# Intra-chunk score stage of the HGRN mixer: new order of the K/Q blocks, 32-wide column tiles, a compact near-diagonal tile, head-major scores, and retuned fill rates

A Trainium2 kernel in Tile, reviewed for correctness before it was run.

## The reference

~~~python
import jax, jax.numpy as jnp
from jax import lax
import numpy as np
D_MODEL = 1024
BATCH = 1
SEQ = 1024
DEPTH = 1
MIX_WIDTH = D_MODEL
HGRN_WIDTH = MIX_WIDTH // 2
HGRN_HEADS = 4
HGRN_HEAD_DIM = HGRN_WIDTH // HGRN_HEADS
CONV_WIDTH = MIX_WIDTH - HGRN_WIDTH
CONV_GROUPS = 8
CONV_K = 3
FFN_CONV_K = 3
D_FF = 2816
CHUNK = 64
EPS = 1e-6
IN_COLS = 4 * HGRN_WIDTH + 3 * CONV_WIDTH
kernel_name = "hgrn2_shortconv_parallel_hybrid"
def rmsnorm(x, g):
    xf = x.astype(jnp.float32)
    y = xf * lax.rsqrt(jnp.mean(xf * xf, axis=-1, keepdims=True) + EPS)
    return (y * g.astype(jnp.float32)).astype(x.dtype)
def causal_dwconv(x, w):
    k = w.shape[0]
    c = x.shape[-1]
    return lax.conv_general_dilated(
        x, w[:, None, :].astype(x.dtype), window_strides=(1,), padding=[(k - 1, 0)],
        dimension_numbers=("NWC", "WIO", "NWC"), feature_group_count=c)
def to_chunks(t):
    b, t_len, _ = t.shape
    t = t.reshape(b, t_len // CHUNK, CHUNK, HGRN_HEADS, HGRN_HEAD_DIM)
    return t.transpose(1, 0, 3, 2, 4)
def from_chunks(t):
    n, b, h, c, d = t.shape
    return t.transpose(1, 0, 3, 2, 4).reshape(b, n * c, h * d)
def hgrn2_chunkwise(q, k, v, log_f):
    bsz = q.shape[0]
    causal = jnp.tril(jnp.ones((CHUNK, CHUNK), dtype=bool))
    def step(state, inp):
        qc, kc, vc, gc = inp
        b = jnp.cumsum(gc, axis=-2)
        diff = b[..., :, None, :] - b[..., None, :, :]
        decay = jnp.exp(jnp.where(causal[:, :, None], diff, -jnp.inf))
        scores = jnp.einsum('bhtk,bhsk,bhtsk->bhts', qc, kc, decay)
        o = (jnp.einsum('bhts,bhsv->bhtv', scores, vc)
             + jnp.einsum('bhtk,bhkv->bhtv', qc * jnp.exp(b), state))
        b_last = b[..., -1:, :]
        state = (jnp.exp(b_last[..., 0, :])[..., None] * state
                 + jnp.einsum('bhsk,bhsv->bhkv', kc * jnp.exp(b_last - b), vc))
        return state, o
    s0 = jnp.zeros((bsz, HGRN_HEADS, HGRN_HEAD_DIM, HGRN_HEAD_DIM), jnp.float32)
    _, o = lax.scan(step, s0, (to_chunks(q), to_chunks(k), to_chunks(v), to_chunks(log_f)))
    return from_chunks(o)
def hgrn2_mixer(q_pre, f_pre, i_pre, g_pre, lb, norm_g):
    dt = q_pre.dtype
    fp = f_pre.astype(jnp.float32)
    lbf = lb.astype(jnp.float32)
    q = jax.nn.silu(q_pre.astype(jnp.float32)) * (HGRN_HEAD_DIM ** -0.5)
    log_f = jnp.logaddexp(jnp.log(lbf), jnp.log1p(-lbf) + jax.nn.log_sigmoid(fp))
    k = (1.0 - lbf) * jax.nn.sigmoid(-fp)
    v = i_pre.astype(jnp.float32)
    o = hgrn2_chunkwise(q, k, v, log_f)
    bsz, t_len, _ = o.shape
    oh = o.reshape(bsz, t_len, HGRN_HEADS, HGRN_HEAD_DIM)
    oh = oh * lax.rsqrt(jnp.mean(oh * oh, axis=-1, keepdims=True) + EPS)
    o = oh.reshape(bsz, t_len, HGRN_WIDTH) * norm_g.astype(jnp.float32)
    return (o * jax.nn.silu(g_pre.astype(jnp.float32))).astype(dt)
def setup_inputs(seed: int = 0) -> dict:
    key = jax.random.key(seed)
    ks = jax.random.split(key, 14)
    f32 = jnp.float32
    def gain(k, shape):
        return 1.0 + 0.05 * jax.random.normal(k, shape, f32)
    return {
        "x": jax.random.normal(ks[0], (BATCH, SEQ, D_MODEL), f32),
        "lb_param": jax.random.normal(ks[1], (DEPTH, HGRN_WIDTH), f32),
        "w_in": jax.random.normal(ks[2], (DEPTH, D_MODEL, IN_COLS), f32) * D_MODEL ** -0.5,
        "w_out": jax.random.normal(ks[3], (DEPTH, MIX_WIDTH, D_MODEL), f32) * MIX_WIDTH ** -0.5,
        "conv_w": jax.random.normal(ks[4], (DEPTH, CONV_K, CONV_WIDTH), f32) * CONV_K ** -0.5,
        "ffn_w_up": jax.random.normal(ks[5], (DEPTH, D_MODEL, 2 * D_FF), f32) * D_MODEL ** -0.5,
        "ffn_conv_w": jax.random.normal(ks[6], (DEPTH, FFN_CONV_K, 2 * D_FF), f32) * FFN_CONV_K ** -0.5,
        "ffn_w_down": jax.random.normal(ks[7], (DEPTH, D_FF, D_MODEL), f32) * D_FF ** -0.5,
        "hgrn_norm_g": gain(ks[8], (DEPTH, HGRN_WIDTH)),
        "pre_mix_g": gain(ks[9], (DEPTH, D_MODEL)),
        "post_mix_g": gain(ks[10], (DEPTH, D_MODEL)),
        "pre_ffn_g": gain(ks[11], (DEPTH, D_MODEL)),
        "post_ffn_g": gain(ks[12], (DEPTH, D_MODEL)),
    }
def reference(x, lb_param, w_in, w_out, conv_w, ffn_w_up, ffn_conv_w, ffn_w_down,
              hgrn_norm_g, pre_mix_g, post_mix_g, pre_ffn_g, post_ffn_g):
    lb_all = jnp.cumsum(jax.nn.softmax(lb_param.astype(jnp.float32), axis=0), axis=0)
    lb_all = lb_all - lb_all[0:1]
    split_pts = [HGRN_WIDTH * j for j in range(1, 5)] + [4 * HGRN_WIDTH + CONV_WIDTH * j for j in range(1, 3)]
    for l in range(DEPTH):
        h = rmsnorm(x, pre_mix_g[l])
        z = jnp.einsum('btd,dc->btc', h, w_in[l])
        q_p, f_p, i_p, g_p, gate_b, gate_c, conv_h = jnp.split(z, split_pts, axis=-1)
        mix_a = hgrn2_mixer(q_p, f_p, i_p, g_p, lb_all[l], hgrn_norm_g[l])
        mix_b = gate_b * causal_dwconv(gate_c * conv_h, conv_w[l])
        mix = jnp.einsum('btc,cd->btd', jnp.concatenate([mix_a, mix_b], axis=-1), w_out[l])
        x = x + rmsnorm(mix, post_mix_g[l])
        h = rmsnorm(x, pre_ffn_g[l])
        u = causal_dwconv(jnp.einsum('btd,df->btf', h, ffn_w_up[l]), ffn_conv_w[l])
        gate, val = jnp.split(u, 2, axis=-1)
        y = jnp.einsum('btf,fd->btd', jax.nn.silu(gate) * val, ffn_w_down[l])
        x = x + rmsnorm(y, post_ffn_g[l])
    return x
_drawn_inputs = setup_inputs
def setup_inputs(seed=0):
    import zlib
    import numpy as np
    out = dict(_drawn_inputs(seed))
    spreads = {}
    factors = {'hgrn_norm_g': 2.737}
    for name, (base, spread) in spreads.items():
        noise = np.random.default_rng([zlib.crc32(name.encode()), seed]).standard_normal(out[name].shape)
        drawn = base * np.exp(spread * noise) if base else spread * noise
        out[name] = __import__('jax').numpy.asarray(drawn.astype(out[name].dtype))
    for name, factor in factors.items():
        out[name] = (out[name] * factor).astype(out[name].dtype)
    return out
~~~

## The kernel before

This version passed the check below.

Parts that the change does not touch are left out, as marked.

~~~python
from collections import deque
from contextlib import ExitStack, nullcontext
import numpy as np
import concourse.bass as bass
import concourse.tile as tile
from concourse import mybir
from concourse._compat import with_exitstack
F32 = mybir.dt.float32
F32R = mybir.dt.float32r
I32 = mybir.dt.int32
U8 = mybir.dt.uint8
AF = mybir.ActivationFunctionType
ALU = mybir.AluOpType
P = 128
D = 1024
T = 1024
TH = 512
NH = 2
KD = D // P
H = 4
C = 128
NC_H = TH // C
FF = 2816
NF = FF // P
NG = NF // 2
KH = KD // 2
EPS = 1e-6
LEVELS = (1, 2, 4, 8, 16, 32, 64)
X = 8 * C
LINE = 64
WARM = 9
V_LB, V_HG, V_PRE, V_PREF, V_CONV, V_FCONV = 0, 4, 8, 16, 24, 36
V_N = V_FCONV + 3 * 2 * NF
G = 2
GH = G * H
W = C // 2
N_MASK = C + W * (len(LEVELS) - 1)
@with_exitstack
def decoder_kernel(ctx: ExitStack, tc: tile.TileContext, x, xT, w_sq, w_cv, w_out, w_up, w_dn,
                   vecs, post_g, ident_d, masks_d, out):
    nc = tc.nc
    PSUM = bass.MemoryType.PSUM
    cp = ctx.enter_context(tc.tile_pool(name="const", bufs=1))
    scope1, scope_m, scope_z, scope2 = ExitStack(), ExitStack(), ExitStack(), ExitStack()
    rp = ctx.enter_context(tc.tile_pool(name="side", bufs=1, side="right"))
    hp = ctx.enter_context(tc.tile_pool(name="halves", bufs=1))
    zp = scope1.enter_context(tc.tile_pool(name="z", bufs=1))
    wp = scope1.enter_context(tc.tile_pool(name="w", bufs=3))
    mp = scope_m.enter_context(tc.tile_pool(name="rows", bufs=1, side="right"))
    zh = scope_z.enter_context(tc.tile_pool(name="z_early", bufs=1, side="right"))
    ap = scope2.enter_context(tc.tile_pool(name="act", bufs=1, side="right"))
    dp = ctx.enter_context(tc.tile_pool(name="scratch", bufs=1, space=bass.MemoryType.DRAM))
    scope_ps = ExitStack()
    ps_mm = scope_ps.enter_context(tc.tile_pool(name="ps_mm", bufs=4, space=PSUM))
    ps_ax = scope_ps.enter_context(tc.tile_pool(name="ps_ax", bufs=4, space=PSUM))
    vec = cp.tile([P, V_N + LINE // 4], F32, name="vec")
    side = rp.tile([P, LINE // 2], F32, name="side")
    neg, warm = side[:, :KH], side[:, KH : KH + 1]
    ones = cp.tile([P, P], F32, name="ones")
    ident = cp.tile([P, P], F32, name="ident")
    m_diag = zp.tile([P, C], U8, name="m_diag")
    m_lev = zp.tile([P, len(LEVELS) - 1, 2, W // 2, GH], U8, name="m_lev")
    conv_halo = zp.tile([P, 4, 2], F32, name="conv_halo")
    x00 = ap.tile([P, TH], F32, tag="x", bufs=4, name="xT0_0")
    nc.sync.dma_start(x00[:], xT[0, :, 0, :])
    nc.scalar.dma_start(vec[:, :V_N], vecs)
    nc.vector.memset(ones[:], 1.0)
    nc.scalar.activation(warm, ones[:, 0:1], AF.Exp)
    ones_r = zp.tile([P, P], F32R, name="ones_r")
    nc.vector.tensor_copy(ones_r[:], ones[:])
    pw = ps_ax.tile([P, P], F32, tag="ax", name="pw")
    for _ in range(WARM):
        nc.tensor.matmul(pw[:], ones[:], ones[:], start=True, stop=True)
    x1_d = dp.tile([NH, NC_H, P, D], F32, name="x1_d")
    a1_d = dp.tile([P, KD, TH], F32, name="a1_d")
    s_d = dp.tile([P, 7, NG, TH], F32, name="s_d")
    f_d = dp.tile([NF, P, 2, TH], F32, name="f_d")
    def vcol(i):
        return vec[:, i : i + 1]
    def cv(name, dt=F32, shape=(P, TH)):
        return ap.tile(list(shape), dt, tag="cv", bufs=5, name=name)
    def hslot(name):
        return hp.tile([P, TH], F32R, tag="h", bufs=16, name=name)
    def mslot(name):
        return mp.tile([P, D], F32, tag="m", bufs=4, name=name)
    def xslot(name):
        return ap.tile([P, TH], F32, tag="x", bufs=4, name=name)
    smalls = [mp]
    def small(name, n=4):
        return smalls[0].tile([P, n], F32, tag="small", bufs=24, name=name)
    def aux(name, shape=(P, TH)):
        return ps_ax.tile(list(shape), F32, tag="ax", name=name)
    def post_gain(i, pool):
        t = pool.tile([P, D], F32, tag="pg", bufs=1, name=f"pg{i}")
        nc.sync.dma_start(t[:], post_g[i].partition_broadcast(P))
        return t
    def split(src, hi, lo):
        nc.scalar.copy(hi, src)
        nc.vector.tensor_tensor(lo, src, hi.bitcast(F32), ALU.subtract)
    front = []
    def load_w(src, shape, name, pieces=1, queue=None, gains=None):
        raw = wp.tile(list(shape), F32, tag="wraw", bufs=3, name=f"r_{name}")
        hi = wp.tile(list(shape), F32R, tag="whi", name=f"h_{name}")
        lo = wp.tile(list(shape), F32R, tag="wlo", name=f"l_{name}")
# ... lines 105 to 122 left out
        return hi, lo
    def rstd(ssq, n, name, more=None):
        w = ssq.shape[1]
        t = small(f"rt_{name}", 2 * w)
# ... lines 127 to 143 left out
    def tick(n=1):
        for _ in range(n):
            if fill:
                fill.popleft()()
    def mm3_fm(ps, whi, wlo, ahi, alo, first, last, more=False):
        nc.tensor.matmul(ps, whi, ahi, start=first, stop=False, skip_group_check=more)
        nc.tensor.matmul(ps, whi, alo, start=False, stop=False, skip_group_check=more)
        return nc.tensor.matmul(ps, wlo, ahi, start=False, stop=last, skip_group_check=more)
    def mm3_tm(ps, ahi, alo, whi, wlo, first, last, more=False):
        nc.tensor.matmul(ps, ahi, whi, start=first, stop=False, skip_group_check=more)
        nc.tensor.matmul(ps, ahi, wlo, start=False, stop=False, skip_group_check=more)
        return nc.tensor.matmul(ps, alo, whi, start=False, stop=last, skip_group_check=more)
    def gemm_tile(src, act, name):
        whi, wlo = load_w(src, (P, KD, P), name)
        ps = ps_mm.tile([P, TH], F32, tag="mm", name=f"p_{name}")
# ... lines 159 to 161 left out
    def gemm_quad(src, act, name, token_major, groups, order=None, pieces=1, rate=1, hooks=None, queue=None,
                  gains=None, banks=None, between=None):
        order = order or list(range(len(act)))
        pss = [] if banks else [ps_mm.tile([P, TH], F32, tag="mm", name=f"p_{name}_{j}") for j in range(4)]
        ws, i0 = {}, 0
        for gi, n in enumerate(groups):
# ... lines 168 to 172 left out
            for j in range(4):
                if len(pss) <= j:
                    pss.append(banks(f"p_{name}_{j}"))
                for i in ks:
                    whi, wlo = (w[:, i % 2, :] for w in ws[i // 2])
                    js = slice(j * P, (j + 1) * P)
                    ahi, alo = act[order[i]]
                    first, last = i == 0, i == len(act) - 1
                    if token_major:
                        mm = mm3_tm(pss[j][:], ahi[:, js], alo[:, js], whi, wlo, first, last)
                    else:
                        mm = mm3_fm(pss[j][:], whi[:, js], wlo[:, js], ahi, alo, first, last)
                if between and gi + j == 0:
                    between(mm.ins)
                r = rate[i0 // 2] if isinstance(rate, tuple) else rate
                if (i0 + n) % 2 == 0 and j % (4 // r) == 4 // r - 1:
                    tick()
            i0 += n
            if hooks and gi in hooks:
                hooks[gi]()
        return pss
    PAIRS = (2, 2, 2, 2)
    def zt(tag, shape, dt=F32, bufs=1, name=None):
        pool = zh if tag in ("S", "F", "UW") else zp
        return pool.tile(list(shape), dt, tag=tag, bufs=bufs, name=name or tag)
    F_first = zt("F", (P, 2, 8, C), name="F0")
    S = zt("S", (P, 2, C, GH))
    nc.gpsimd.memset(S[:], 0.0)
    sums = []
    def make_h(hf):
        act = []
        for k in range(KD):
            if hf + k == 0:
                xk = x00
            else:
                xk = xslot(f"xT{hf}_{k}")
                nc.sync.dma_start(xk[:], xT[hf, :, k, :])
            hi, lo = hslot(f"hi{hf}_{k}"), hslot(f"lo{hf}_{k}")
            g = vcol(V_PRE + k)
            scaled = nc.scalar.mul(hi[:], xk[:], g)
            with tc.issue_after(front[0].ins):
                nc.vector.scalar_tensor_tensor(lo[:], xk[:], g, hi[:].bitcast(F32), ALU.mult, ALU.subtract)
            act.append((hi[:], lo[:]))
            if hf == 0:
                yield act
                if k == 0:
                    acc = cv("acc")
                    with tc.issue_after(scaled.ins):
                        nc.scalar.square(acc[:], xk[:])
                    sums.append(acc)
                else:
                    sq = cv(f"sq_{k}")
                    nc.scalar.square(sq[:], xk[:])
                    nc.vector.tensor_tensor(sums[0][:], sums[0][:], sq[:], ALU.add)
        yield act
    def stats(hf):
        ssq = small(f"ssx{hf}")
        for c in range(NC_H):
            xc = mslot(f"xs{hf}_{c}")
            nc.sync.dma_start(xc[:], x[hf, c])
            nc.scalar.activation(xc[:], xc[:], AF.Square, accum_out=ssq[:, c : c + 1])
        return rstd(ssq[:], D, f"x{hf}")
    def by_token(hf, r, ps):
        nc.tensor.transpose(ps, r[:], ident[:])
        t = zt("rt", (NC_H, C), name=f"rt{hf}")
        nc.scalar.copy(t[:], ps)
        rd = dp.tile([NC_H, C], F32, name=f"rd{hf}")
        nc.scalar.dma_start(rd, t[:])
        rb = zt("rb", (P, TH), name=f"rb{hf}")
        nc.gpsimd.dma_start(rb[:], rd.rearrange("c p -> (c p)").partition_broadcast(P))
        return rb
    def for_values(hf, r):
        rq = small(f"rq{hf}")
        nc.gpsimd.tensor_scalar(rq[:], r[:], float(P) ** -0.5, None, ALU.mult)
        return rq
    def evac_f(hf, pss, rb):
        F = zt("F", (P, 2, 8, C), name=f"F{hf}") if hf else F_first
        UW = zt("UW", (P, 4, 8, C), name=f"UW{hf}")
        Fv = F.rearrange("p x (g j) t -> p x g j t", j=H)
        kv = UW.rearrange("p (x s) (g j) t -> p x s g j t", x=2, j=H)[:, :, 0]
        for j, ps in enumerate(pss):
            t = cv(f"tf{hf}_{j}")
            nc.vector.tensor_tensor(t[:], ps[:], rb[:], ALU.mult)
            tv = t.rearrange("p (g x t) -> p x g t", g=2, x=2)
            fj, kj = Fv[:, :, :, j, :], kv[:, :, :, j, :]
            nc.scalar.activation(fj, tv, AF.Sigmoid)
            nc.scalar.activation(kj, tv, AF.Sigmoid, scale=-1.0)
            nc.vector.tensor_scalar(fj, fj, oml[:, j : j + 1], lb[:, j : j + 1], ALU.mult, ALU.add)
            nc.vector.tensor_scalar(kj, kj, oml[:, j : j + 1], None, ALU.mult)
        return F, UW
    def evac_q(hf, pss, rb, UW):
        nc.scalar.activation(warm, UW[:, 2, 7, 0:1], AF.Silu)
        qv = UW.rearrange("p (x s) (g j) t -> p x s g j t", x=2, j=H)[:, :, 1]
        for j, ps in enumerate(pss):
            t = cv(f"tq{hf}_{j}")
            nc.vector.tensor_tensor(t[:], ps[:], rb[:], ALU.mult)
            nc.scalar.activation(qv[:, :, :, j, :], t.rearrange("p (g x t) -> p x g t", g=2, x=2), AF.Silu)
    def evac_v(hf, pss, rq):
        v = []
        for c, ps in enumerate(pss):
            t = zt("v", (P, TH), bufs=4, name=f"v{hf}_{c}")
            nc.scalar.mul(t[:], ps[:], rq[:, c : c + 1])
            v.append(t)
        return v
    def evac_g(hf, pss, r):
        gg = []
        for c, ps in enumerate(pss):
            t = zt("gg", (P, TH), bufs=4, name=f"gg{hf}_{c}")
            nc.scalar.activation(t[:], ps[:], AF.Silu, scale=r[:, c : c + 1])
            gg.append(t)
        return gg
    def score_steps(hf, F, UW):
        kq = {}
        def products(xi, g):
            gs = slice(g * H, (g + 1) * H)
            p = cv(f"kq{hf}_{xi}_{g}", shape=(P, C, H))
            nc.vector.tensor_tensor(
                p.rearrange("p t i -> p i t"), UW[:, 2 * xi, gs, :], UW[:, 2 * xi + 1, gs, :], ALU.mult)
            hi = cv(f"kqh{hf}_{xi}_{g}", F32R, (P, C, H))
            lo = cv(f"kql{hf}_{xi}_{g}", F32R, (P, C, H))
            split(p[:], hi[:], lo[:])
            kq[xi, g] = hi, lo
        def diag(xi, g):
            gs = slice(g * H, (g + 1) * H)
            hi, lo = kq[xi, g]
            ps = aux(f"sd{hf}_{xi}_{g}", (P, C, H))
            nc.tensor.matmul(ps[:], ones_r[:], hi[:], start=True, stop=False)
            nc.tensor.matmul(ps[:], ones_r[:], lo[:], start=False, stop=True)
            nc.vector.copy_predicated(S[:, xi, :, gs], m_diag[:].unsqueeze(2).to_broadcast([P, C, H]), ps[:])
            if xi == 1:
                q = UW.rearrange("p (x s) g t -> p x s g t", x=2)[:, :, 1, gs, :]
                nc.vector.tensor_tensor(q, q, F[:, :, gs, :], ALU.mult)
        def view(t, width, offset, *dims):
            return bass.AP(tensor=t[:].tensor, offset=offset, ap=[[width, P], *[list(d) for d in dims]])
        lhss = {}
        def prepare(li):
            h = LEVELS[li]
            lhss[li] = zt("lhs", (P, GH, C), name=f"lhs{hf}_{li}")
            nc.scalar.copy(lhss[li].rearrange("p i (b two h) -> p (i b) two h", two=2, h=h),
                           view(UW, 4 * X, 0, (2 * h, X // (2 * h)), (3 * X + h, 2), (1, h)))
        def level(li):
            h = LEVELS[li]
            n = X // (2 * h)
            ps = aux(f"sl{hf}_{li}", (P, 2, W // 2, GH) if h < W else (P, W, GH))
            lhs = lhss.pop(li)
            halves = [slice(w * W, (w + 1) * W) for w in range(2)]
            for i in range(GH):
                for w, ws in enumerate(halves):
                    if h < W:
                        rhs = view(UW, 4 * X, X + i * C + w * W + h, (X - h, 2), (2 * h, W // (2 * h)), (1, h))
                    else:
                        rhs = view(UW, 4 * X, X + i * C + (h, X)[w], (1, h))
                    nc.tensor.matmul(ps[ws, ..., i], lhs[:, i, ws], rhs, start=True, stop=True, tile_position=(0, w * W))
            u = view(UW, 4 * X, 0, (3 * X + h, 2), (2 * h, n), (1, h))
            nc.vector.tensor_tensor(u, u, view(F, 2 * X, h, (X - h, 2), (2 * h, n), (0, h)), ALU.mult)
            w = view(UW, 4 * X, X + h, (X - h, 2), (2 * h, n), (1, h))
            nc.vector.tensor_tensor(w, w, view(F, 2 * X, 0, (X + h, 2), (2 * h, n), (0, h)), ALU.mult)
            left = view(F, 2 * X, 0, (X, 2), (2 * h, n))
            nc.vector.tensor_tensor(left, left, view(F, 2 * X, h, (X, 2), (2 * h, n)), ALU.mult)
            for w, ws in enumerate(halves):
                if h < W:
                    sv = S[ws]
                    to = bass.AP(tensor=sv.tensor, offset=sv.offset + (w * W + h) * GH,
                                 ap=[list(sv.ap[0]), [X - h * GH, 2], [2 * h * GH, W // (2 * h)], [1, h * GH]])
                    nc.vector.copy_predicated(
                        to, m_lev[ws, li].rearrange("p x (b h) i -> p x b (h i)", h=h),
                        ps[ws].rearrange("p x (b h) i -> p x b (h i)", h=h))
                else:
                    nc.scalar.copy(S[ws, w, (1 - w) * W : (2 - w) * W], ps[ws])
        def chain(*fs):
            def run():
                for f, *args in fs:
                    f(*args)
            return run
        xg = [(xi, g) for g in range(2) for xi in range(2)]
        steps = [chain((products, *xg[0]))] + [chain()] * (2 * hf)
        for i in range(4):
            steps.append(chain((diag, *xg[i]), *([(products, *xg[i + 1])] if i < 3 else []),
                               *([(prepare, 0)] if i == 3 else [])))
        for li in range(len(LEVELS)):
            steps.append(chain((level, li), *([(prepare, li + 1)] if li + 1 < len(LEVELS) else [])))
        return steps
    st = [None]
    def chunk_steps(hf, F, UW, v, gg, ma):
        ma_hi, ma_lo = ma
        shared = {}
        def make(c):
            n = f"{hf}_{c}"
            xi, g = c % 2, c // 2
            first = hf == 0 and c == 0
            last = hf == NH - 1 and c == NC_H - 1
            K, Q = UW[:, 2 * xi], UW[:, 2 * xi + 1]
            hs = [(j, g * H + j, slice(j * C, (j + 1) * C)) for j in range(H)]
            box = {}
            def scores():
                if c == 1:
                    shared["even"] = zt("lhs", (P, GH, C), name=f"even{hf}")
                    for gi in range(G):
                        shared[gi] = cv(f"odd{hf}_{gi}", shape=(P, H, C))
                        nc.scalar.copy(shared[gi].rearrange("p i t -> p t i"), S[:, 1, :, gi * H : (gi + 1) * H])
                    nc.scalar.copy(shared["even"].rearrange("p i t -> p t i"), S[:, 0])
                ps = aux(f"so{n}", (P, H, C))
                for j in range(H):
                    nc.tensor.transpose(ps[:, j, :], shared[g][:, j], ident[:])
                odd = S[:, 1].rearrange("p t i -> p (t i)").rearrange("p (i t) -> p i t", t=C)
                shared["odd"] = odd
                nc.scalar.copy(odd[:, g * H : (g + 1) * H], ps[:])
            def output():
                if not last:
                    pk = aux(f"kt{n}")
                    for _, ph, js in hs:
                        nc.tensor.transpose(pk[:, js], K[:, ph, :], ident[:])
                    kt = zt("tmp", (P, TH), bufs=2, name=f"kts{n}")
                    nc.scalar.copy(kt[:], pk[:])
                    box["kt"] = kt
                po = aux(f"o{n}")
                for _, ph, js in hs:
                    if not first:
                        nc.tensor.matmul(po[:, js], Q[:, ph, :], st[0][:, js], start=True, stop=False)
                    nc.tensor.matmul(po[:, js], shared[("even", "odd")[xi]][:, ph, :], v[c][:, js], start=first, stop=True)
                ssq = small(f"sso{n}")
                junk = cv(f"junk{n}")
                for j, _, js in hs:
                    nc.scalar.activation(junk[:, js], po[:, js], AF.Square, accum_out=ssq[:, j : j + 1])
                r = rstd(ssq[:], C, f"o{n}")
                mx = zt("tmp", (P, TH), bufs=2, name=f"mx{n}")
                for j, _, js in hs:
                    nc.vector.scalar_tensor_tensor(
                        mx[:, js], po[:, js], r[:, j : j + 1], gg[c][:, js], ALU.mult, ALU.mult)
                box["mx"] = mx
            def state():
                if not last:
                    kt = box["kt"]
                    pst = aux(f"st{n}")
                    for _, _, js in hs:
                        nc.tensor.matmul(pst[:, js], kt[:, js], v[c][:, js], start=True, stop=True)
                    new = zt("state", (P, TH), bufs=2, name=f"state{n}")
                    if first:
                        nc.vector.tensor_copy(new[:], pst[:])
                    else:
                        for _, ph, js in hs:
                            nc.vector.scalar_tensor_tensor(
                                new[:, js], st[0][:, js], F[:, xi, ph, 0:1], pst[:, js], ALU.mult, ALU.add)
                    st[0] = new
            def finish():
                cs = slice(c * C, (c + 1) * C)
                pt = aux(f"mt{n}", (P, H, C))
                for j, _, js in hs:
# ... lines 421 to 426 left out
    def z_conv(hf, act, rb, rates, at_end):
# ... lines 428 to 461 left out
        return res
    def normed(pss, nh, gain, ssq, ms, name):
        for c in range(NC_H):
            if nh == 0:
# ... lines 466 to 470 left out
    def out_proj(hf, mix, gain, hooks=None):
# ... lines 472 to 483 left out
        def residual(c):
# ... lines 485 to 487 left out
            for nh in range(2):
                ns = slice(nh * TH, (nh + 1) * TH)
                to = xs[c][nh][:] if hf else m[:, ns]
                nc.vector.scalar_tensor_tensor(to, m[:, ns], rs[0][:, c : c + 1], xs[c][nh][:], ALU.mult, ALU.add)
                if hf:
                    nc.sync.dma_start(x1_d[hf, c][:, ns], to)
            if not hf:
                nc.sync.dma_start(x1_d[hf, c], m[:])
            for i in range(2):
                junk = cv(f"j1{hf}_{c}_{i}")
                nc.scalar.activation(junk[:], xs[c][i][:] if hf else m[:, i * TH : (i + 1) * TH], AF.Square,
                                     accum_out=s1[:, 4 * i + c : 4 * i + c + 1])
# ... lines 500 to 502 left out
        def normalize(c):
            if not hf:
                nc.vector.tensor_scalar(ms[c][:], ms[c][:], rs[1][:, c : c + 1], None, ALU.mult)
                return
            with tc.high_priority():
                for nh in range(2):
                    nc.vector.tensor_scalar(ms[c][:, nh * TH : (nh + 1) * TH], xs[c][nh][:], rs[1][:, c : c + 1], None,
                                            ALU.mult)
        for nh in range(2):
            if nh and hf:
                for c in range(NC_H):
                    rows(c)
            pss = gemm_quad(w_out[nh], mix, f"wo{hf}_{nh}", True, (2, 2, 4) if nh and hf else PAIRS, order=[4, 5, 6, 7, 0, 1, 2, 3],
                            gains={i: [vcol(V_HG + 2 * i), vcol(V_HG + 2 * i + 1)] for i in range(2)},
                            hooks=hooks if nh == 0 else None, rate=(2, 2, 1, 1) if hf + nh == 0 else 1)
            normed(pss, nh, gain, ssq, ms, f"o{hf}")
        fill.extend([scale, *(lambda c=c: residual(c) for c in range(NC_H)), scale2,
                     *(lambda c=c: normalize(c) for c in range(NC_H))])
        return ms
    def transposed(ps, ms, k):
        for c in range(NC_H):
            nc.tensor.transpose(ps[:, c * C : (c + 1) * C], ms[c][:, k * P : (k + 1) * P], ident[:])
        return ps
    def make_a1(ms, act):
        for k in range(KD):
            pv = transposed(aux(f"ht_{k}")[:], ms, k)
            hi, lo = hslot(f"uhi_{k}"), hslot(f"ulo_{k}")
            g = vcol(V_PREF + k)
            raw = cv(f"a1_{k}")
            nc.scalar.mul(hi[:], pv, g)
            nc.scalar.mul(raw[:], pv, g)
            nc.vector.tensor_tensor(lo[:], raw[:], hi[:].bitcast(F32), ALU.subtract)
            nc.sync.dma_start(a1_d[:, k, :], raw[:])
            act.append((hi[:], lo[:]))
    hgen = make_h(0)
    class Lazy:
# ... lines 539 to 541 left out
        def __getitem__(self, k):
            while len(self.made) <= k:
                self.made = next(hgen)
            return self.made[k]
    lbt = zp.tile([P, 6, H], F32, name="lbt")
    lbp = vec[:, V_LB : V_LB + H]
    e_, s_, lb, oml = (lbt[:, i, :] for i in range(4))
    def lower_bound():
# ... lines 550 to 554 left out
        nc.vector.tensor_scalar(oml, lb, -1.0, 1.0, ALU.mult, ALU.add)
    first = {}
    def stats_a():
        for _ in hgen:
            pass
        nc.sync.dma_start(ident[:], ident_d)
        lower_bound()
    def scale_a(behind):
        with tc.high_priority():
            pc = aux("pc", (P, NC_H + P))
            with tc.issue_after(behind):
                for c in range(NC_H):
                    nc.tensor.matmul(pc[:, c : c + 1], sums[0][:, c * C : (c + 1) * C], ones[:, 0:1], start=True, stop=True)
            first["r"] = rstd(pc[:, :NC_H], D, "x0")
            first["rows"] = by_token(0, first["r"], pc[:NC_H, NC_H:])
    def scale_a_rows():
        nc.scalar.activation(warm, first["r"][:, 0:1], AF.Sigmoid)
        first["FU"] = evac_f(0, pss, first["rows"])
    act_a = Lazy()
    pss = gemm_quad(w_sq[0], act_a, "f0", False, (1, 1, 1, 1, 1, 1, 1, 1), pieces=2, queue=(nc.sync, nc.scalar),
                    hooks={7: stats_a})
    qss = gemm_quad(w_sq[1], act_a, "q0", False, PAIRS, hooks={0: scale_a_rows}, banks=aux, between=scale_a)
    r0 = first["r"]
    rb0, (F0, UW0) = first["rows"], first["FU"]
    rq0 = for_values(0, r0)
    evac_q(0, qss, rb0, UW0)
    mf = xslot("mf")
    nc.sync.dma_start(mf[:], masks_d)
    nc.gpsimd.tensor_copy(m_diag[:], mf[:, :C])
    mv = mf[:, C:].rearrange("p (l x n) -> p l x n", x=2, n=W // 2)
    for l in range(len(LEVELS) - 1):
        nc.gpsimd.tensor_copy(m_lev[:, l], mv[:, l].unsqueeze(3).to_broadcast([P, 2, W // 2, GH]))
    def mixers(hf, act, F, UW, rb, rq, r, ma, rates, conv_rates, at_end=None):
        v = evac_v(hf, gemm_quad(w_sq[2], act, f"i{hf}", True, PAIRS, rate=rates[0]), rq)
        gg = evac_g(hf, gemm_quad(w_sq[3], act, f"g{hf}", True, PAIRS, rate=rates[1]), r)
        fill.extend(chunk_steps(hf, F, UW, v, gg, ma))
        mb = z_conv(hf, act, rb, conv_rates, at_end)
        return [(ma[0][:, j, :], ma[1][:, j, :]) for j in range(H)] + mb
    def ma_tiles(hf):
        return [zt(t, (P, H, TH), F32R, name=f"{t}{hf}") for t in ("mah", "mal")]
    act_b = []
    later = []
    fill.extend(score_steps(0, F0, UW0))
    mix_a = mixers(0, act_a, F0, UW0, rb0, rq0, r0, ma_tiles(0), (1, (1, 1, 1, 2)), (1, 1, 1, 2, 1, 2, 1, 2, 1, 2, 2, 2),
                   at_end=(lambda: later.append(stats(1)), lambda: act_b.extend(list(make_h(1))[-1])))
    r1 = later[0]
    rb1 = by_token(1, r1, aux("pt", (NC_H, C))[:])
    rq1 = for_values(1, r1)
    pss = gemm_quad(w_sq[0], act_b, "f1", False, PAIRS)
    tick(len(fill))
    nc.gpsimd.memset(S[:, 1], 0.0)
    F1, UW1 = evac_f(1, pss, rb1)
    gain = post_gain(0, ap)
    evac_q(1, gemm_quad(w_sq[1], act_b, "q1", False, PAIRS), rb1, UW1)
    fill.extend(score_steps(1, F1, UW1))
    x1a = out_proj(0, mix_a, gain)
    mix_b = mixers(1, act_b, F1, UW1, rb1, rq1, r1, ma_tiles(1), (1, 2), (1, 2, 1, 1, 2, 1, 1, 2, 1, 1, 2, 1))
    a1 = []
    x1b = out_proj(1, mix_b, gain, hooks={0: lambda: make_a1(x1a, a1), 1: lambda: tick(len(fill))})
    a_hi, a_lo = {}, {}
    def take(op, hi, lo):
# ... lines 616 to 618 left out
    line, free = [], []
    def product(ps, w, i, op, first=False, in_line=True):
        hi, lo = w
        with tc.issue_after(line[-1]) if in_line and line else nullcontext():
            mms = [mm3_fm(ps, hi[:, i, k], lo[:, i, k], a_hi[op][k], a_lo[op][k], first and k == 0, k == KH - 1,
                          not first).ins for k in range(KH)]
        (line if in_line else free).append(mms[-1] if in_line else mms)
    order = [j + s * NG for j in range(NG) for s in range(2)]
    box = [{} for _ in order]
    AHEAD = (0, 2, 4, 6, 8, 10, 12, 14, 16, 18)
    tc.keep_in_program_order(
        nc.vector.tensor_scalar(neg, vec[:, V_PREF : V_PREF + KH], -1.0, None, ALU.mult))
    ah_w = zh.tile([P, 2, 2, KH, P], F32, tag="F", name="ah_w")
    ah_x = zh.tile([P, 2, 2, 2, KH, P], F32R, tag="UW", name="ah_x")
    ah_f = zh.tile([P, 2, 2, TH], F32, tag="S", name="ah_f")
    def ahead(ns, keep):
        for i, n in enumerate(ns):
            nc.sync.dma_start(ah_w[:, i], w_up[order[n]][:, 0:2])
            for p in (1, 0):
                split(ah_w[:, i, p], ah_x[:, i, 0, p], ah_x[:, i, 1, p])
# ... lines 639 to 651 left out
    fp = scope_l.enter_context(tc.tile_pool(name="ffn", bufs=1, reuse_waits="tile"))
    pa, pb = [None], [None]
    def ft(tag, shape, name, bufs=1, dt=F32, pool=None):
        return (pool or fp).tile(list(shape), dt, tag=tag, bufs=bufs, name=name)
    casts = {}
    def parts(src, tags, shape, name, bufs=1, pool=None, behind=None):
        hi = ft(tags[0], shape, f"h{name}", bufs, F32R, pool)
        lo = ft(tags[1], shape, f"l{name}", bufs, F32R, pool)
# ... lines 660 to 667 left out
    def two_banks(pool, name):
        return pool.tile([P, 2, TH], F32, tag="two", name=name)
# ... lines 670 to 771 left out
    PIN = [(6, 3), (7, 1), (9, 1), (12, 1)]
# ... lines 773 to 782 left out
    for k in range(KH):
        a11, a12 = raws[k]
        q1, q2 = cv(f"q1_{k}"), cv(f"q2_{k}")
        pt = [ps_mm.tile([P, TH], F32, tag="mm", name=f"ht{k + i * KH}") for i in range(2)]
# ... lines 787 to 808 left out
    pa[0] = scope_a.enter_context(tc.tile_pool(name="ffn_a", bufs=1, side="right", reuse_waits="tile"))
    pb[0] = scope_b.enter_context(tc.tile_pool(name="ffn_b", bufs=1, side="right", reuse_waits="tile"))
    ps_v = ctx.enter_context(tc.tile_pool(name="ps_v", bufs=2, space=PSUM, reuse_waits="tile"))
    scope_g = ExitStack()
    ps_g = scope_g.enter_context(tc.tile_pool(name="ps_g", bufs=2, space=PSUM, reuse_waits="tile"))
# ... lines 814 to 840 left out
    GR = [(0, 2), (2, 2), (4, 2), (6, 1), (7, 2), (9, 2)]
    S_AT = {1: 0, 7: 1, 2: 2, 4: 3, 5: 4, 6: 5, 3: 6}
    EARLY = 2
# ... lines 844 to 858 left out
    fp = ctx.enter_context(tc.tile_pool(name="down", bufs=1, reuse_waits="tile"))
    ts = {}
    def raw_w(kh, nh, i, n, name):
        t = ft("wr", (P, 2, TH), name, 8)
        nc.sync.dma_start(t[:, :n], w_dn[kh, nh, :, i : i + n])
# ... lines 864 to 895 left out
    def down_granule(op, gi):
# ... lines 897 to 907 left out
        return [tuple(t[:, k] for pr in res for t in pr) for k in range(n)]
    def down_product(op, pss, first=False, joined=0, made=(), done=None):
        runs = [[gi] for gi in range(len(GR) - joined)] + ([list(range(len(GR) - joined, len(GR)))] if joined else [])
        for gis in runs:
# ... lines 912 to 924 left out
    def row(name):
        return hp.tile([P, TH], F32, tag="h", bufs=16, name=name)
    def keep(pss, name):
# ... lines 928 to 932 left out
        return res
    def result(hf, nh, c, ps, more=None):
        ns = slice(nh * TH, (nh + 1) * TH)
        m = ms[hf][c][:, ns]
# ... lines 937 to 959 left out
    dr = ctx.enter_context(tc.tile_pool(name="down_rows", bufs=1, side="right", reuse_waits="tile"))
# ... lines 961 to 964 left out
    s1 = keep(bx, "ds1_")
    down_product(2, by, True)
    down_product(6, bx)
    for c in range(NC_H):
# ... lines 969 to 973 left out
    ps_d = ctx.enter_context(tc.tile_pool(name="ps_d", bufs=4, space=PSUM, reuse_waits="tile"))
    bz = [ps_d.tile([P, TH], F32, tag="mm", name=f"pZ{c}")[:] for c in range(NC_H)]
    for c in range(NC_H):
        nc.scalar.copy(bz[c], s3[c][:])
    down_product(5, by, True)
    for c in range(NC_H):
        result(1, 1, c, by[c], s3[c])
# ... lines 981 to 986 left out
        finish_rows(1, [c])
    down_product(4, bz, joined=4, done=last_rows)
def _masks():
    p = np.arange(C)[:, None]
    t = p // W * W + np.arange(W)
    m = [np.eye(C)]
    for h in LEVELS[:-1]:
        same = p // (2 * h) == t // (2 * h)
        left_p, left_t = (p // h) % 2 == 0, (t[0] // h) % 2 == 0
        m += [(same & left_p)[:, ~left_t], (same & ~left_p)[:, left_t]]
    return np.concatenate(m, axis=1).astype(np.float32)
def _tiles(w):
    return np.ascontiguousarray(w.reshape(-1, P, w.shape[1] // P, P).transpose(2, 1, 0, 3))
def _quads(w):
    return np.ascontiguousarray(w.reshape(-1, 2, P, w.shape[1] // TH, TH).transpose(3, 0, 2, 1, 4))
def kernel(**inputs):
    import concourse.bacc as _bacc
    from concourse.bass_utils import run_bass_kernel_spmd as _run
    a = {k: np.asarray(v) for k, v in inputs.items()}
    x = np.ascontiguousarray(a["x"][0].reshape(NH, NC_H, C, D))
    xT = np.ascontiguousarray(a["x"][0].reshape(NH, TH, KD, P).transpose(0, 3, 2, 1))
    w_in = _quads(a["w_in"][0])
    w_sq = np.ascontiguousarray(w_in[[1, 0, 2, 3]])
    b_, c_, h_ = (_tiles(a["w_in"][0][:, TH * i : TH * (i + 1)]) for i in (4, 5, 6))
    w_cv = np.ascontiguousarray(np.stack([c_, h_, b_], axis=1).reshape(12, P, KD, P))
    w_up = _tiles(a["ffn_w_up"][0]).reshape(2, NF, P, 2, KH, P)
    w_up = np.ascontiguousarray(np.stack([w_up[0, :, :, 1], w_up[0, :, :, 0], w_up[1, :, :, 0], w_up[1, :, :, 1]], 2))
    w_dn = np.ascontiguousarray(a["ffn_w_down"][0].reshape(2, NG, P, 2, TH).transpose(0, 3, 2, 1, 4))
    def cols(v, n):
        return v.reshape(n, P).T
    def conv_cols(w, n):
        return w.reshape(3, n, P).transpose(2, 1, 0).reshape(P, 3 * n)
    vecs = np.ascontiguousarray(np.concatenate([
        cols(a["lb_param"][0], 4), cols(a["hgrn_norm_g"][0], 4), cols(a["pre_mix_g"][0], 8), cols(a["pre_ffn_g"][0], 8),
        conv_cols(a["conv_w"][0], 4), conv_cols(a["ffn_conv_w"][0], 2 * NF)], axis=1))
# ... lines 1022 to 1028 left out
    args = [nc.dram_tensor(n, v.shape, mybir.dt.from_np(v.dtype), kind="ExternalInput").ap()
            for n, v in arrays.items()]
    args.append(nc.dram_tensor("out", (NH, NC_H, C, D), F32, kind="ExternalOutput").ap())
# ... lines 1032 to 1036 left out
~~~

## The change

The change makes the binary-level intra-chunk scores cheaper. Levels below 32 and the diagonal are computed on four 32-column tiles of the PE array and merged under small masks into a compact tile `near`. Levels 32 and 64 are copied straight into `S`, which is now stored head by head so that output matmuls and transposes read it directly. `UW` is reordered to K0, Q1, Q0, K1, and the next level's stationary operand is prepared after only half of the decay updates. The rates at which background steps are issued are adjusted to the shorter step list.

~~~diff
--- before.py
+++ after.py
@@ -30,12 +30,12 @@
 LINE = 64
 WARM = 9
 V_LB, V_HG, V_PRE, V_PREF, V_CONV, V_FCONV = 0, 4, 8, 16, 24, 36
 V_N = V_FCONV + 3 * 2 * NF
-G = 2
-GH = G * H
-W = C // 2
-N_MASK = C + W * (len(LEVELS) - 1)
+GH = 2 * H
+W = 32
+LOW = sum(h < W for h in LEVELS)
+N_MASK = W * (1 + LOW)
 @with_exitstack
 def decoder_kernel(ctx: ExitStack, tc: tile.TileContext, x, xT, w_sq, w_cv, w_out, w_up, w_dn,
                    vecs, post_g, ident_d, masks_d, out):
     nc = tc.nc
@@ -58,17 +58,17 @@
     neg, warm = side[:, :KH], side[:, KH : KH + 1]
     ones = cp.tile([P, P], F32, name="ones")
     ident = cp.tile([P, P], F32, name="ident")
     m_diag = zp.tile([P, C], U8, name="m_diag")
-    m_lev = zp.tile([P, len(LEVELS) - 1, 2, W // 2, GH], U8, name="m_lev")
+    m_lev = zp.tile([P, LOW, 2, W // 2, GH], U8, name="m_lev")
     conv_halo = zp.tile([P, 4, 2], F32, name="conv_halo")
     x00 = ap.tile([P, TH], F32, tag="x", bufs=4, name="xT0_0")
     nc.sync.dma_start(x00[:], xT[0, :, 0, :])
     nc.scalar.dma_start(vec[:, :V_N], vecs)
     nc.vector.memset(ones[:], 1.0)
     nc.scalar.activation(warm, ones[:, 0:1], AF.Exp)
-    ones_r = zp.tile([P, P], F32R, name="ones_r")
-    nc.vector.tensor_copy(ones_r[:], ones[:])
+    near = zp.tile([P, 2, W, GH], F32, name="near")
+    nc.gpsimd.memset(near[:], 0.0)
     pw = ps_ax.tile([P, P], F32, tag="ax", name="pw")
     for _ in range(WARM):
         nc.tensor.matmul(pw[:], ones[:], ones[:], start=True, stop=True)
     x1_d = dp.tile([NH, NC_H, P, D], F32, name="x1_d")
@@ -195,9 +195,9 @@
     def zt(tag, shape, dt=F32, bufs=1, name=None):
         pool = zh if tag in ("S", "F", "UW") else zp
         return pool.tile(list(shape), dt, tag=tag, bufs=bufs, name=name or tag)
     F_first = zt("F", (P, 2, 8, C), name="F0")
-    S = zt("S", (P, 2, C, GH))
+    S = zt("S", (P, 2, 8, C))
     nc.gpsimd.memset(S[:], 0.0)
     sums = []
     def make_h(hf):
         act = []
@@ -244,30 +244,34 @@
     def for_values(hf, r):
         rq = small(f"rq{hf}")
         nc.gpsimd.tensor_scalar(rq[:], r[:], float(P) ** -0.5, None, ALU.mult)
         return rq
+    K_AT, Q_AT = (0, 3), (2, 1)
+    def view(t, width, offset, *dims):
+        return bass.AP(tensor=t[:].tensor, offset=offset, ap=[[width, P], *[list(d) for d in dims]])
     def evac_f(hf, pss, rb):
         F = zt("F", (P, 2, 8, C), name=f"F{hf}") if hf else F_first
         UW = zt("UW", (P, 4, 8, C), name=f"UW{hf}")
         Fv = F.rearrange("p x (g j) t -> p x g j t", j=H)
-        kv = UW.rearrange("p (x s) (g j) t -> p x s g j t", x=2, j=H)[:, :, 0]
         for j, ps in enumerate(pss):
             t = cv(f"tf{hf}_{j}")
             nc.vector.tensor_tensor(t[:], ps[:], rb[:], ALU.mult)
             tv = t.rearrange("p (g x t) -> p x g t", g=2, x=2)
-            fj, kj = Fv[:, :, :, j, :], kv[:, :, :, j, :]
+            fj, kj = Fv[:, :, :, j, :], view(UW, 4 * X, j * C, (3 * X, 2), (H * C, 2), (1, C))
             nc.scalar.activation(fj, tv, AF.Sigmoid)
             nc.scalar.activation(kj, tv, AF.Sigmoid, scale=-1.0)
             nc.vector.tensor_scalar(fj, fj, oml[:, j : j + 1], lb[:, j : j + 1], ALU.mult, ALU.add)
             nc.vector.tensor_scalar(kj, kj, oml[:, j : j + 1], None, ALU.mult)
         return F, UW
     def evac_q(hf, pss, rb, UW):
-        nc.scalar.activation(warm, UW[:, 2, 7, 0:1], AF.Silu)
-        qv = UW.rearrange("p (x s) (g j) t -> p x s g j t", x=2, j=H)[:, :, 1]
+        nc.scalar.activation(warm, UW[:, 3, 7, 0:1], AF.Silu)
+        qv = UW.rearrange("p y (g j) t -> p y g j t", j=H)
         for j, ps in enumerate(pss):
             t = cv(f"tq{hf}_{j}")
             nc.vector.tensor_tensor(t[:], ps[:], rb[:], ALU.mult)
-            nc.scalar.activation(qv[:, :, :, j, :], t.rearrange("p (g x t) -> p x g t", g=2, x=2), AF.Silu)
+            for xi in range(2):
+                nc.scalar.activation(
+                    qv[:, Q_AT[xi], :, j, :], t.rearrange("p (g x t) -> p x g t", g=2, x=2)[:, xi], AF.Silu)
     def evac_v(hf, pss, rq):
         v = []
         for c, ps in enumerate(pss):
             t = zt("v", (P, TH), bufs=4, name=f"v{hf}_{c}")
@@ -282,102 +286,98 @@
             gg.append(t)
         return gg
     def score_steps(hf, F, UW):
         kq = {}
-        def products(xi, g):
-            gs = slice(g * H, (g + 1) * H)
-            p = cv(f"kq{hf}_{xi}_{g}", shape=(P, C, H))
-            nc.vector.tensor_tensor(
-                p.rearrange("p t i -> p i t"), UW[:, 2 * xi, gs, :], UW[:, 2 * xi + 1, gs, :], ALU.mult)
-            hi = cv(f"kqh{hf}_{xi}_{g}", F32R, (P, C, H))
-            lo = cv(f"kql{hf}_{xi}_{g}", F32R, (P, C, H))
-            split(p[:], hi[:], lo[:])
-            kq[xi, g] = hi, lo
-        def diag(xi, g):
-            gs = slice(g * H, (g + 1) * H)
-            hi, lo = kq[xi, g]
-            ps = aux(f"sd{hf}_{xi}_{g}", (P, C, H))
-            nc.tensor.matmul(ps[:], ones_r[:], hi[:], start=True, stop=False)
-            nc.tensor.matmul(ps[:], ones_r[:], lo[:], start=False, stop=True)
-            nc.vector.copy_predicated(S[:, xi, :, gs], m_diag[:].unsqueeze(2).to_broadcast([P, C, H]), ps[:])
+        def products(xi):
+            for g in range(2):
+                gs = slice(g * H, (g + 1) * H)
+                kq[xi, g] = cv(f"kq{hf}_{xi}_{g}", shape=(P, H, C))
+                nc.vector.tensor_tensor(kq[xi, g][:], UW[:, K_AT[xi], gs, :], UW[:, Q_AT[xi], gs, :], ALU.mult)
+        def diag(xi):
+            ps = aux(f"sd{hf}_{xi}", (P, GH, W))
+            for g in range(2):
+                for q in range(C // W):
+                    ws = slice(q * W, (q + 1) * W)
+                    nc.tensor.matmul(ps[ws, g * H : (g + 1) * H], ones[:, :W], kq[xi, g][:, :, ws], start=True, stop=True,
+                                     tile_position=(0, q * W))
+            nc.vector.copy_predicated(near[:, xi], m_diag[:, :W].unsqueeze(2).to_broadcast([P, W, GH]),
+                                      ps.rearrange("p i t -> p t i"))
             if xi == 1:
-                q = UW.rearrange("p (x s) g t -> p x s g t", x=2)[:, :, 1, gs, :]
-                nc.vector.tensor_tensor(q, q, F[:, :, gs, :], ALU.mult)
-        def view(t, width, offset, *dims):
-            return bass.AP(tensor=t[:].tensor, offset=offset, ap=[[width, P], *[list(d) for d in dims]])
+                for x in range(2):
+                    q = UW[:, Q_AT[x]]
+                    nc.vector.tensor_tensor(q, q, F[:, x], ALU.mult)
         lhss = {}
         def prepare(li):
             h = LEVELS[li]
             lhss[li] = zt("lhs", (P, GH, C), name=f"lhs{hf}_{li}")
             nc.scalar.copy(lhss[li].rearrange("p i (b two h) -> p (i b) two h", two=2, h=h),
-                           view(UW, 4 * X, 0, (2 * h, X // (2 * h)), (3 * X + h, 2), (1, h)))
+                           view(UW, 4 * X, 0, (2 * h, X // (2 * h)), (X + h, 2), (1, h)))
         def level(li):
             h = LEVELS[li]
             n = X // (2 * h)
-            ps = aux(f"sl{hf}_{li}", (P, 2, W // 2, GH) if h < W else (P, W, GH))
+            low, wide = h < W, max(h, W)
+            ps = aux(f"sl{hf}_{li}", (P, 2, W // 2, GH) if low else (P, wide, GH))
             lhs = lhss.pop(li)
-            halves = [slice(w * W, (w + 1) * W) for w in range(2)]
+            parts = [slice(t, t + wide) for t in range(0, C, wide)]
             for i in range(GH):
-                for w, ws in enumerate(halves):
-                    if h < W:
-                        rhs = view(UW, 4 * X, X + i * C + w * W + h, (X - h, 2), (2 * h, W // (2 * h)), (1, h))
+                for q, ws in enumerate(parts):
+                    if low:
+                        rhs = view(UW, 4 * X, 2 * X + i * C + ws.start + h, (X - h, 2), (2 * h, W // (2 * h)), (1, h))
                     else:
-                        rhs = view(UW, 4 * X, X + i * C + (h, X)[w], (1, h))
-                    nc.tensor.matmul(ps[ws, ..., i], lhs[:, i, ws], rhs, start=True, stop=True, tile_position=(0, w * W))
-            u = view(UW, 4 * X, 0, (3 * X + h, 2), (2 * h, n), (1, h))
+                        rhs = view(UW, 4 * X, 2 * X + i * C + ws.start + (h, X - h)[q % 2], (1, h))
+                    nc.tensor.matmul(ps[ws, ..., i], lhs[:, i, ws], rhs, start=True, stop=True, tile_position=(0, ws.start))
+            u = view(UW, 4 * X, 0, (X + h, 2), (2 * h, n), (1, h))
             nc.vector.tensor_tensor(u, u, view(F, 2 * X, h, (X - h, 2), (2 * h, n), (0, h)), ALU.mult)
-            w = view(UW, 4 * X, X + h, (X - h, 2), (2 * h, n), (1, h))
+            if li + 1 < len(LEVELS):
+                prepare(li + 1)
+            w = view(UW, 4 * X, 2 * X + h, (X - h, 2), (2 * h, n), (1, h))
             nc.vector.tensor_tensor(w, w, view(F, 2 * X, 0, (X + h, 2), (2 * h, n), (0, h)), ALU.mult)
             left = view(F, 2 * X, 0, (X, 2), (2 * h, n))
             nc.vector.tensor_tensor(left, left, view(F, 2 * X, h, (X, 2), (2 * h, n)), ALU.mult)
-            for w, ws in enumerate(halves):
-                if h < W:
-                    sv = S[ws]
-                    to = bass.AP(tensor=sv.tensor, offset=sv.offset + (w * W + h) * GH,
-                                 ap=[list(sv.ap[0]), [X - h * GH, 2], [2 * h * GH, W // (2 * h)], [1, h * GH]])
-                    nc.vector.copy_predicated(
-                        to, m_lev[ws, li].rearrange("p x (b h) i -> p x b (h i)", h=h),
-                        ps[ws].rearrange("p x (b h) i -> p x b (h i)", h=h))
-                else:
-                    nc.scalar.copy(S[ws, w, (1 - w) * W : (2 - w) * W], ps[ws])
+            if low:
+                nc.vector.copy_predicated(
+                    view(near, 2 * W * GH, h * GH, (W * GH - h * GH, 2), (2 * h * GH, W // (2 * h)), (1, h * GH)),
+                    m_lev[:, li].rearrange("p x (b h) i -> p x b (h i)", h=h),
+                    ps.rearrange("p x (b h) i -> p x b (h i)", h=h))
+                return lambda: None
+            def put():
+                for q, ws in enumerate(parts):
+                    ts = parts[q ^ 1]
+                    nc.scalar.copy(S[ws, q % 2, :, ts], ps[ws].rearrange("p t i -> p i t"))
+            return put
+        def put_near(xi):
+            for t in range(0, C, W):
+                ws = slice(t, t + W)
+                nc.scalar.copy(S[ws, xi, :, ws], near[ws, xi].rearrange("p t i -> p i t"))
+        def step(li):
+            put = level(li)
+            put()
+            if li >= LOW:
+                put_near(li - LOW)
         def chain(*fs):
             def run():
                 for f, *args in fs:
                     f(*args)
             return run
-        xg = [(xi, g) for g in range(2) for xi in range(2)]
-        steps = [chain((products, *xg[0]))] + [chain()] * (2 * hf)
-        for i in range(4):
-            steps.append(chain((diag, *xg[i]), *([(products, *xg[i + 1])] if i < 3 else []),
-                               *([(prepare, 0)] if i == 3 else [])))
-        for li in range(len(LEVELS)):
-            steps.append(chain((level, li), *([(prepare, li + 1)] if li + 1 < len(LEVELS) else [])))
-        return steps
+        steps = [chain((products, 0))] + [chain()] * (2 * hf)
+        steps += [chain((diag, 0), (products, 1)), chain((diag, 1), (prepare, 0))]
+        return steps + [chain((step, li)) for li in range(len(LEVELS))]
     st = [None]
     def chunk_steps(hf, F, UW, v, gg, ma):
         ma_hi, ma_lo = ma
-        shared = {}
         def make(c):
             n = f"{hf}_{c}"
             xi, g = c % 2, c // 2
             first = hf == 0 and c == 0
             last = hf == NH - 1 and c == NC_H - 1
-            K, Q = UW[:, 2 * xi], UW[:, 2 * xi + 1]
+            K, Q = UW[:, K_AT[xi]], UW[:, Q_AT[xi]]
             hs = [(j, g * H + j, slice(j * C, (j + 1) * C)) for j in range(H)]
             box = {}
             def scores():
-                if c == 1:
-                    shared["even"] = zt("lhs", (P, GH, C), name=f"even{hf}")
-                    for gi in range(G):
-                        shared[gi] = cv(f"odd{hf}_{gi}", shape=(P, H, C))
-                        nc.scalar.copy(shared[gi].rearrange("p i t -> p t i"), S[:, 1, :, gi * H : (gi + 1) * H])
-                    nc.scalar.copy(shared["even"].rearrange("p i t -> p t i"), S[:, 0])
                 ps = aux(f"so{n}", (P, H, C))
-                for j in range(H):
-                    nc.tensor.transpose(ps[:, j, :], shared[g][:, j], ident[:])
-                odd = S[:, 1].rearrange("p t i -> p (t i)").rearrange("p (i t) -> p i t", t=C)
-                shared["odd"] = odd
-                nc.scalar.copy(odd[:, g * H : (g + 1) * H], ps[:])
+                for j, ph, _ in hs:
+                    nc.tensor.transpose(ps[:, j, :], S[:, 1, ph, :], ident[:])
+                nc.scalar.copy(S[:, 1, g * H : (g + 1) * H, :], ps[:])
             def output():
                 if not last:
                     pk = aux(f"kt{n}")
                     for _, ph, js in hs:
@@ -388,9 +388,9 @@
                 po = aux(f"o{n}")
                 for _, ph, js in hs:
                     if not first:
                         nc.tensor.matmul(po[:, js], Q[:, ph, :], st[0][:, js], start=True, stop=False)
-                    nc.tensor.matmul(po[:, js], shared[("even", "odd")[xi]][:, ph, :], v[c][:, js], start=first, stop=True)
+                    nc.tensor.matmul(po[:, js], S[:, xi, ph, :], v[c][:, js], start=first, stop=True)
                 ssq = small(f"sso{n}")
                 junk = cv(f"junk{n}")
                 for j, _, js in hs:
                     nc.scalar.activation(junk[:, js], po[:, js], AF.Square, accum_out=ssq[:, j : j + 1])
@@ -513,9 +513,9 @@
                 for c in range(NC_H):
                     rows(c)
             pss = gemm_quad(w_out[nh], mix, f"wo{hf}_{nh}", True, (2, 2, 4) if nh and hf else PAIRS, order=[4, 5, 6, 7, 0, 1, 2, 3],
                             gains={i: [vcol(V_HG + 2 * i), vcol(V_HG + 2 * i + 1)] for i in range(2)},
-                            hooks=hooks if nh == 0 else None, rate=(2, 2, 1, 1) if hf + nh == 0 else 1)
+                            hooks=hooks if nh == 0 else None, rate=(2, 1, 1, 1) if hf + nh == 0 else 1)
             normed(pss, nh, gain, ssq, ms, f"o{hf}")
         fill.extend([scale, *(lambda c=c: residual(c) for c in range(NC_H)), scale2,
                      *(lambda c=c: normalize(c) for c in range(NC_H))])
         return ms
@@ -578,12 +578,12 @@
     rb0, (F0, UW0) = first["rows"], first["FU"]
     rq0 = for_values(0, r0)
     evac_q(0, qss, rb0, UW0)
     mf = xslot("mf")
-    nc.sync.dma_start(mf[:], masks_d)
-    nc.gpsimd.tensor_copy(m_diag[:], mf[:, :C])
-    mv = mf[:, C:].rearrange("p (l x n) -> p l x n", x=2, n=W // 2)
-    for l in range(len(LEVELS) - 1):
+    nc.sync.dma_start(mf[:, :N_MASK], masks_d)
+    nc.gpsimd.tensor_copy(m_diag[:, :W], mf[:, :W])
+    mv = mf[:, W:N_MASK].rearrange("p (l x n) -> p l x n", x=2, n=W // 2)
+    for l in range(LOW):
         nc.gpsimd.tensor_copy(m_lev[:, l], mv[:, l].unsqueeze(3).to_broadcast([P, 2, W // 2, GH]))
     def mixers(hf, act, F, UW, rb, rq, r, ma, rates, conv_rates, at_end=None):
         v = evac_v(hf, gemm_quad(w_sq[2], act, f"i{hf}", True, PAIRS, rate=rates[0]), rq)
         gg = evac_g(hf, gemm_quad(w_sq[3], act, f"g{hf}", True, PAIRS, rate=rates[1]), r)
@@ -594,9 +594,9 @@
         return [zt(t, (P, H, TH), F32R, name=f"{t}{hf}") for t in ("mah", "mal")]
     act_b = []
     later = []
     fill.extend(score_steps(0, F0, UW0))
-    mix_a = mixers(0, act_a, F0, UW0, rb0, rq0, r0, ma_tiles(0), (1, (1, 1, 1, 2)), (1, 1, 1, 2, 1, 2, 1, 2, 1, 2, 2, 2),
+    mix_a = mixers(0, act_a, F0, UW0, rb0, rq0, r0, ma_tiles(0), (1, 1), (1, 1, 1, 2, 1, 1, 2, 1, 1, 2, 2, 1),
                    at_end=(lambda: later.append(stats(1)), lambda: act_b.extend(list(make_h(1))[-1])))
     r1 = later[0]
     rb1 = by_token(1, r1, aux("pt", (NC_H, C))[:])
     rq1 = for_values(1, r1)
@@ -607,9 +607,9 @@
     gain = post_gain(0, ap)
     evac_q(1, gemm_quad(w_sq[1], act_b, "q1", False, PAIRS), rb1, UW1)
     fill.extend(score_steps(1, F1, UW1))
     x1a = out_proj(0, mix_a, gain)
-    mix_b = mixers(1, act_b, F1, UW1, rb1, rq1, r1, ma_tiles(1), (1, 2), (1, 2, 1, 1, 2, 1, 1, 2, 1, 1, 2, 1))
+    mix_b = mixers(1, act_b, F1, UW1, rb1, rq1, r1, ma_tiles(1), ((1, 1, 1, 2), 2), (1, 2, 1, 1, 2, 1, 1, 2, 1, 1, 2, 1))
     a1 = []
     x1b = out_proj(1, mix_b, gain, hooks={0: lambda: make_a1(x1a, a1), 1: lambda: tick(len(fill))})
     a_hi, a_lo = {}, {}
     def take(op, hi, lo):
@@ -986,14 +986,14 @@
         result(1, 0, c, bz[c])
         finish_rows(1, [c])
     down_product(4, bz, joined=4, done=last_rows)
 def _masks():
-    p = np.arange(C)[:, None]
-    t = p // W * W + np.arange(W)
-    m = [np.eye(C)]
-    for h in LEVELS[:-1]:
+    p = np.arange(C)[:, None] % W
+    t = np.arange(W)
+    m = [p == t]
+    for h in LEVELS[:LOW]:
         same = p // (2 * h) == t // (2 * h)
-        left_p, left_t = (p // h) % 2 == 0, (t[0] // h) % 2 == 0
+        left_p, left_t = (p // h) % 2 == 0, (t // h) % 2 == 0
         m += [(same & left_p)[:, ~left_t], (same & ~left_p)[:, left_t]]
     return np.concatenate(m, axis=1).astype(np.float32)
 def _tiles(w):
     return np.ascontiguousarray(w.reshape(-1, P, w.shape[1] // P, P).transpose(2, 1, 0, 3))
~~~

## The check

The check is the build for the chip, then a run in the instruction-level simulator with its race detector on. The run must end, and the outputs must be finite and agree with the reference within bounds. The ways it can end:

A. it passes
B. a data race: two accesses to the same memory (SBUF, PSUM or DRAM) that nothing orders, a PSUM bank conflict among them
C. a semaphore race: a wait that different increments can meet, or an increment or clear that is not ordered with a wait and can change what the wait sees
D. deadlock or hang: instructions wait on each other for ever, whether the build finds the cycle, the simulator stops, or the run times out
E. NaN or inf turns up in an output or on the way
F. wrong values: finite, but they differ from the reference by more than the check allows
G. a read of memory that was never written or still holds another tile's data, or an access out of bounds
H. the build refuses the kernel: no space, an operand or instruction that the hardware rules do not allow, or a check of the builder such as low-precision accumulation
I. the chip stops the program with an error

## The review, before the run

**Block order.** `K_AT, Q_AT = (0, 3), (2, 1)` puts K0, Q1, Q0, K1 at 0, X, 2X, 3X.
- `evac_f` writes K through `view(UW, 4 * X, j * C, (3 * X, 2), (H * C, 2), (1, C))`. This covers blocks 0 and 3, indexed x, g, t, the same axes as `tv` and `fj`.
- `evac_q` fills blocks 2 and 1. The warm-up read `UW[:, 3, 7, 0:1]` is K1, already written.

**Level operands.**
- `prepare` reads K0 at left positions and, at `X + h`, Q1 at right positions.
- The low `rhs` starts at `2X + h` (Q0 right) and steps `X - h` to 3X (K1 left).
- For h ≥ 32, `(h, X - h)[q % 2]` gives Q0 one block later for even q and K1 one block earlier for odd q.

**Decay and early prepare.** The `u` update touches only blocks 0 and 1, and `w` only blocks 2 and 3. `prepare(li + 1)` between them therefore sees its inputs complete. F offsets pair K0 with F0 right, Q1 with F1 left, Q0 with F0 left, and K1 with F1 right. The single `lhs` slot is retaken only after the current level's matmuls are emitted.

**Diagonal.** `products(1)` precedes `diag(1)`, which alone multiplies Q by F, so both products use raw Q. `ones[:, :W]` gives [32, 4, 32] outputs; four quadrants and two head groups fill all of `ps`. The operands are F32 throughout, as in the column-tiled level matmuls of the passing version.

**Masks.** `LOW` is 5 and `N_MASK` is 32·6 = 192. `_masks` yields 32 + 5·(16+16) = 192 columns. Only `mf[:, :N_MASK]` and `m_diag[:, :W]` are written and read.

**`near`.** It is zeroed once. The diagonal and levels 1 to 16 rewrite the same masked triangles in both halves, and the other triangles are never written. The view stays inside its 512-element row: x=0 starts at `h * GH`, x=1 at `W * GH`. All five low levels precede `put_near(0)` at li=5.

**`S`.**
- Level 32 writes blocks (0,1), (2,3) for even chunks and (1,0), (3,2) for odd; level 64 writes the 64-wide corners; `put_near` writes the four diagonal blocks. The rest relies on the zero memset.
- Odd chunks are transposed in place, so `S[:, 1]` is dirty after half 0. `nc.gpsimd.memset(S[:, 1], 0.0)` runs after `tick(len(fill))` and before `score_steps(1)` is queued. `S[:, 0]` keeps its pattern.

**In-place transpose.** A second call of `scores` on one group would undo the transpose, and its callers are not shown. The old `output` of chunk 0 needed `shared["even"]`, made in `scores` of c=1, so odd-chunk scores already came first. Half 0 now has 8 + 16 = 24 ticks against 10 score steps, which fits 14 chunk steps: two `scores` plus four each of output, state and finish.

**PSUM and partitions.** Tiles are 256 or 512 fp32 values, at most one bank. Every column is written before it is read, and each level and diagonal matmul has start and stop set, so no group of theirs spans matmuls. Slices start at 0/32/64/96 with 32 partitions or 0/64 with 64. The TensorE skill page lists 96 as a legal column position.

**Space and slots.** `zp` loses `ones_r` (512 B) and 1792 B of `m_lev`, and gains 2048 B for `near`: a net saving of 256 B. At most four `kq` tiles share the five `cv` slots, where the old stage could hold five. The two odd-score copies are gone.

**Ordering.** All new accesses go through Tile tensors, including the `view` patterns, a form the passing version already used. DVE operands all start at partition 0.

**Rates.** Tuples have 4 and 12 entries as required. Half 1 empties the 13 pending steps in 5 + 8 ticks, so `x1a` is normalised before `make_a1`.

**Least trusted place.** `tile_position=(0, ws.start)` at column 96 with 128 rows is new here; the unseen step list around the in-place transpose comes next.

A 0.83, B 0.02, C 0.01, D 0.03, E 0.01, F 0.04, G 0.02, H 0.03, I 0.01

Forecast: A

## The result

The version passed the check. It also gave the right result on a Trainium2 chip.

## Why

The version passed the simulator check with the race detector on, and gave the right result on a chip. No earlier attempt or ablation is shown, so each slip below is reasoned and not run.

**Block order.** Three groups of code must agree on K0, Q1, Q0, K1.
- The writers are the `view(UW, 4 * X, j * C, (3 * X, 2), ...)` in `evac_f` and `qv[:, Q_AT[xi], ...]` in `evac_q`.
- The level code reads its stationary operand from blocks 0 and 1 through `(X + h, 2)`. It reads its moving operand from blocks 2 and 3 through `2 * X + ... + h` and `(X - h, 2)`.
- `products`, the Q update in `diag` and the chunk code use `K_AT` and `Q_AT`.

A leftover `3 * X + h` in `prepare` would have stepped from K0 to right-hand K1 instead of Q1: finite, wrong scores.

**Early `prepare`.** `u` changes only blocks 0 and 1, and `w` only blocks 2 and 3. `prepare(li + 1)` reads blocks 0 and 1 and stands after `u`, so its values are complete. Placed before `u`, it would have copied operands without this level's decay. The one `lhs` slot is retaken after the level's matmuls stand in the code, so Tile can make the copy wait for them.

**The compact tile.** `near` keeps 32 columns per partition, and the masks select pairs within one 32-wide quadrant. `_masks` gives 32 + 5·32 = 192 columns, equal to `N_MASK`. The unselected triangles keep the zero of `nc.gpsimd.memset(near[:], 0.0)`. Without that line `put_near` would have read unwritten memory, which the simulator fills with NaN. `put_near` first runs at li = 5, after levels 1, 2, 4, 8 and 16 have merged.

**Levels 32 and 64.** At h = 32 there are four parts. Even `q` writes blocks (0,1) and (2,3) of the even chunks, and odd `q` writes (1,0) and (3,2) of the odd ones, through `parts[q ^ 1]`. Each `ps` tile holds 256 or 512 fp32 values, at most one bank. Every level and diagonal matmul is its own start-and-stop group, so a later start can clear bits without spoiling an unfinished sum, in line with the rule on the Trainium skill's "PSUM — Partial Sum Buffer" page.

**In-place transpose.** With `S` as `(P, 2, 8, C)`, writing heads `g * H : (g + 1) * H` touches only those heads. The old token-major storage needed separate copies before the overwrite. The four PE transposes read `S` before the scalar copy writes it, and Tile sees both through the tile. Afterwards the odd scores occupy the other triangle. `nc.gpsimd.memset(S[:, 1], 0.0)`, after `tick(len(fill))`, clears them before half 1. Without it, half 1 would have carried old scores in places its own writes never reach.

**Fill rates.** If the omitted body of `z_conv` ticks as its rates say, `mixers(0, ...)` has 8 + 16 = 24 ticks. The `f1` product adds 4, and `tick(len(fill))` drains any remainder before `UW` is refilled and before `out_proj(0, ...)`. Half 1 queues 12 score steps. `out_proj(0, ...)` runs 5 + 4 = 9 of them, leaving 3, and appends 10. The 5 + 8 ticks of the next two products empty those 13, so `x1a` is normalised before `make_a1`.

The evidence does not settle the number and order of chunk steps in the omitted lines, the numerical margin against the bounds, or whether the change saves time.

## On a chip

In general a simulator pass can leave open effects of real engine timing and PE tiling, such as those of four 32-column tiles of fp32 matmuls writing quadrants of one bank. Here the reported chip run also gave the right result, and the Trainium skill's "TensorE: Matmul & The Clock Gate" page lists output starts 0/32/64/96 as valid column tiles; whether every chip run would agree rests on nothing shown.

## The review in hindsight

The forecast was right. The step that decided it was tracing the new block order through every user: "The `u` update touches only blocks 0 and 1, and `w` only blocks 2 and 3". That cleared both the reordered operands and the early `prepare`. The second was following the dirty odd half of `S` to `nc.gpsimd.memset(S[:, 1], 0.0)`, which clears half 0's transposed scores before half 1 writes its own. That line was already in the passing version.

One support was weaker than it reads. "24 ticks against 10 score steps, which fits 14 chunk steps" infers a step list from rates alone, and a rate sum does not prove a step count. The pacing did not depend on it: `tick(len(fill))` drains whatever remains before half 0's mixer output is used. The claim that `scores` runs once per group did depend on it, because a second call would transpose the scores back and no drain mends that. The printed code does not settle that count; the pass agrees with one call per group. The place named as least trusted, column 96 with 128 rows, held in the simulator and on the chip.

## What to carry to other kernels

When blocks inside a shared buffer are reordered, recompute the offset and step of every raw access pattern that reads or writes it, and check that each one lands on the block intended at every level. When a tile is written only under masks or only in some blocks, find the write that sets the rest, and find again what clears it before the next trip if it was overwritten in place. When background work is paced by tick rates, separate the counts that only pace it from the drains that correctness needs.
